# A change to a kernel

A Trainium2 kernel in raw Bass. Each change is traced through the code before it is run; then its result is given, and at the end why.

## The inputs

From the reference program:

~~~python
D_MODEL = 1024
BATCH = 1
SEQ = 1024
DEPTH = 1
DEC_BATCH = 8
DEC_SEQ = 4
PAST_LEN = 8192
PAGE_SIZE = 128
EPS = 1e-6
R_WIDTH = D_MODEL
R_HEAD = 64
R_HEADS = R_WIDTH // R_HEAD
R_DECAY_LORA = 64
R_AAA_LORA = 64
R_GATE_LORA = 128
R_COLS = 3 * R_WIDTH + R_DECAY_LORA + R_AAA_LORA + R_GATE_LORA
R_LN_EPS = 64e-5
S5_WIDTH = D_MODEL
S5_GROUP = 16
S5_GROUPS = S5_WIDTH // S5_GROUP
S5_STATE = 64
M_WIDTH = 2 * D_MODEL
M_HEAD = 64
M_HEADS = M_WIDTH // M_HEAD
M_GROUPS = 4
M_HPG = M_HEADS // M_GROUPS
M_STATE = 128
M_CONV = 4
M_CONV_DIM = M_WIDTH + 2 * M_GROUPS * M_STATE
SSD_CHUNK = 128
MEM_LEN = 256
XA_HEADS = 4
XA_HEAD_DIM = D_MODEL // XA_HEADS
D_FF = 4 * D_MODEL
N_BRANCH = 3
IN_SIZES = (N_BRANCH * D_MODEL, R_COLS, S5_WIDTH, M_WIDTH, M_CONV_DIM, M_HEADS)
IN_COLS = sum(IN_SIZES)
kernel_name = 'hybrid_rwkv7_s5_ssd_memxattn_step'
~~~

The reference program's inputs, by name, type and shape:

~~~text
x_prompt: float32 [1, 1024, 1024]
x_sample: float32 [8, 4, 1024]
cache_mem_k: float32 [1, 8, 256, 4, 256]
cache_mem_v: float32 [1, 8, 256, 4, 256]
state_rwkv: float32 [1, 8, 16, 64, 64]
state_rwkv_shift: float32 [1, 8, 3328]
state_s5_re: float32 [1, 8, 64, 64]
state_s5_im: float32 [1, 8, 64, 64]
state_conv: float32 [1, 8, 3, 3072]
state_ssm: float32 [1, 8, 32, 64, 128]
mem_prompt: float32 [1, 256, 1024]
norm_mix_pre: float32 [1, 1024]
norm_mix_post: float32 [1, 1024]
norm_xa_pre: float32 [1, 1024]
norm_xa_post: float32 [1, 1024]
norm_mlp_pre: float32 [1, 1024]
norm_mlp_post: float32 [1, 1024]
norm_mem: float32 [1, 1024]
w_in: float32 [1, 1024, 12576]
w_out: float32 [1, 1024, 1024]
rwkv_mu: float32 [1, 3328]
rwkv_w0: float32 [1, 1024]
rwkv_w2: float32 [1, 64, 1024]
rwkv_a0: float32 [1, 1024]
rwkv_a2: float32 [1, 64, 1024]
rwkv_g2: float32 [1, 128, 1024]
rwkv_k_k: float32 [1, 1024]
rwkv_k_a: float32 [1, 1024]
rwkv_r_k: float32 [1, 16, 64]
rwkv_ln_w: float32 [1, 1024]
rwkv_ln_b: float32 [1, 1024]
w_out_rwkv: float32 [1, 1024, 1024]
s5_a_re: float32 [1, 64, 64]
s5_a_im: float32 [1, 64, 64]
s5_log_dt: float32 [1, 64]
s5_b_re: float32 [1, 64, 64, 16]
s5_b_im: float32 [1, 64, 64, 16]
s5_c_re: float32 [1, 64, 16, 64]
s5_c_im: float32 [1, 64, 16, 64]
s5_d: float32 [1, 1024]
s5_w_glu: float32 [1, 1024, 1024]
w_out_s5: float32 [1, 1024, 1024]
m_conv_w: float32 [1, 4, 3072]
m_conv_b: float32 [1, 3072]
m_dt_bias: float32 [1, 32]
m_a_log: float32 [1, 32]
m_d: float32 [1, 32]
m_norm: float32 [1, 2048]
w_out_mamba: float32 [1, 2048, 1024]
xa_wq: float32 [1, 1024, 1024]
xa_wk: float32 [1, 1024, 1024]
xa_wv: float32 [1, 1024, 1024]
xa_wo: float32 [1, 1024, 1024]
mlp_w1: float32 [1, 1024, 4096]
mlp_w2: float32 [1, 4096, 1024]
~~~

## The kernel

This version passes the check below. Parts that the changes do not touch are left out, as marked.

~~~python
from contextlib import ExitStack
import concourse.bass as bass
from concourse import mybir
F32 = mybir.dt.float32
F32R = mybir.dt.float32r
I32 = mybir.dt.int32
ACT = mybir.ActivationFunctionType
ALU = mybir.AluOpType
AX = mybir.AxisListType
P = 128
D = 1024
KD = D // P
# ... lines 13 to 51 left out
    def __init__(self, k, ctx, name, tiles=KD):
# ... lines 53 to 98 left out
    while any(t is not None for t in due):
# ... lines 100 to 110 left out
        S = lambda n: k.keep(f"pw_{n}")
# ... lines 112 to 122 left out
        self.first, self.last, self.pace = self.edges[part], self.edges[part + 1], pace
        return self
    def at(self, b, c=0.0):
# ... lines 126 to 224 left out
        S = lambda n: k.sem(f"s5u_{n}")
# ... lines 226 to 305 left out
        S = lambda n: k.sem(f"s5p_{n}")
        self.rows_in, self.b_in, self.c_in, self.stated, self.d_in = S("rows_in"), S("b_in"), S("c_in"), S("states_in"), S("d_in")
        self.turned, self.turned_off, self.reduced, self.sines, self.spread = S("turned"), S("turned_off"), S("reduced"), S("sines"), S("spread")
        def sb(name, shape):
            return ctx.enter_context(k.nc.sbuf_tensor(f"s5p_{name}", shape, F32))
# ... lines 311 to 470 left out
        self.k, self.v, self.nc, self.at = k, v, k.nc, at
        S = lambda n: k.sem(f"s5w_{n}")
# ... lines 473 to 511 left out
        k, v, nc, bank = self.k, self.v, self.nc, self.k.bank[5]
# ... lines 513 to 535 left out
        v, bank, activation = self.v, self.k.bank[5], self.nc.scalar.activation
# ... lines 537 to 560 left out
class S5Scan:
    def __init__(self, k, v, at):
        self.k, self.v, self.nc, self.at = k, v, k.nc, at
        S = lambda n: k.sem(f"s5s_{n}")
        (self.sam_in, self.u_turned, self.s_turned, self.u_off, self.s_off, self.driven, self.s_driven, self.drive_off, self.s_drive_off, self.ys_done, self.ys_off,
         self.scanned, self.y_done, self.y_off) = (S(n) for n in ("sam_in", "u_turned", "s_turned", "u_off", "s_off", "driven", "s_driven", "drive_off", "s_drive_off",
# ... lines 567 to 571 left out
    def sync(self, sp):
        k, v = self.k, self.v
        for z in range(ZS):
# ... lines 575 to 578 left out
            sp.dma_start(v.U[:, s, :], k.u_dram[:, z, :]).then_inc(self.u_in[s], 16)
# ... lines 580 to 598 left out
    def tensor(self, pe, weights):
        k, v, nc, bank = self.k, self.v, self.nc, self.k.bank
        for z in range(ZS):
            s, q0 = z % 2, z * QP
            uT, ca, wb, toep = v.uT, v.ca[:, s], v.wb[:, s], v.toep[:, s]
            for i in range(2):
# ... lines 605 to 609 left out
                for j in range(4):
                    g = 4 * i + j
                    last = nc.tensor.transpose(bank[i][:, j * P:(j + 1) * P], v.U[:, s, g * P:(g + 1) * P], k.ident[:, :])
# ... lines 613 to 615 left out
            if z:
                pe.wait_ge(self.s_off, z)
# ... lines 618 to 622 left out
            pe.wait_ge(self.u_off, 2 * (z + 1))
            pe.wait_ge(self.s_off, z + 1)
# ... lines 625 to 665 left out
            for i in range(2):
                yield self.at(z, 0.62 + 0.05 * i)
                pe.wait_ge(self.y_off, 2 * (z + 1))
                for j in range(4):
                    t = 4 * i + j
                    last = nc.tensor.transpose(bank[i][:, j * P:(j + 1) * P], v.U[:, s, t * P:(t + 1) * P], k.ident[:, :])
# ... lines 672 to 686 left out
    def scalar(self, act):
        v, bank, activation = self.v, self.k.bank, self.nc.scalar.activation
        for z in range(ZS):
            s = z % 2
            for i in range(2):
# ... lines 692 to 695 left out
                activation(v.uT[:, 4 * i:4 * i + 4, 0:P], bank[i][:, :].rearrange("p (g n) -> p g n", g=4), ACT.Copy).then_inc(self.u_off, 1)
            yield self.at(z, 0.07)
            act.wait_ge(self.s_turned, z + 1)
            activation(v.uT[:, :, P:144], bank[4][:, 0:P].rearrange("p (g n) -> p g n", g=ZG), ACT.Copy).then_inc(self.s_off, 1)
# ... lines 700 to 707 left out
            for i in range(2):
                yield self.at(z, 0.53 + 0.05 * i)
                act.wait_ge(self.y_done, 2 * z + i + 1)
                activation(v.U[:, s, :].rearrange("b (t q h c) -> b t q h c", t=Q5, h=2, c=GC)[:, :, :, i, :],
# ... lines 712 to 762 left out
    def vector(self, dve):
        k, v, nc, tt, bank = self.k, self.v, self.nc, self.nc.vector.tensor_tensor, self.k.bank
        A, B, G, c, s = v.A, v.B, v.G, v.rc[:, :, :], v.rs[:, :, :]
        er, ei = [bank[2 + ri][:, :].rearrange("p (q n) -> p q n", q=QP) for ri in range(2)]
        for z in range(ZS):
# ... lines 768 to 775 left out
            tt(G[:, 0], A[:, :, :], B[:, :, :], ALU.add)
# ... lines 777 to 781 left out
            tt(G[:, 1], A[:, :, :], B[:, :, :], ALU.subtract)
            for ri in range(2):
                yield self.at(z, 0.23 + 0.02 * ri)
                dve.drain()
                for q in range(QP):
                    nc.vector.tensor_tensor_scan(out=G[:, ri, q, :], data0=v.mag8[:, q0 + q:q0 + q + 1].broadcast_to([P, P]), data1=G[:, ri, q, :], initial=0.0,
# ... lines 788 to 790 left out
            tt(A[:, :, :], G[:, 0], c, ALU.mult)
            tt(B[:, :, :], G[:, 1], s, ALU.mult)
# ... lines 793 to 798 left out
            tt(A[:, :, :], G[:, 0], s, ALU.mult)
            tt(B[:, :, :], G[:, 1], c, ALU.mult)
# ... lines 801 to 810 left out
            for ri, (x, y, o) in enumerate(((hr, hi, ALU.subtract), (hi, hr, ALU.add))):
# ... lines 812 to 815 left out
                dve.wait_ge(self.s_off, z + 1)
# ... lines 817 to 833 left out
def project_and_s5(k, pair, columns):
    nc = k.nc
    v = Kernel()
    with ExitStack() as ctx:
        def sb(name, shape):
            return ctx.enter_context(nc.sbuf_tensor(f"s5_{name}", shape, F32))
# ... lines 840 to 859 left out
        v.U, v.uT, v.rc, v.rs, v.G = sb("U", [P, 2, ZG * P]), sb("uT", [P, ZG, 144]), sb("rc", [P, QP, P]), sb("rs", [P, QP, P]), sb("G", [P, 2, QP, P])
        v.A, v.B, v.ta_, v.tb_ = sb("A", [P, QP, P]), sb("B", [P, QP, P]), sb("ta", [P, QP * 64]), sb("tb", [P, QP * 64])
        v.ab, v.tmp, v.ca, v.wb = sb("ab", [P, 2, QP, 8, GC]), sb("tmp", [P, QP, 9, GC]), sb("ca", [P, 2, 2, QP, 9, GC]), sb("wb", [P, 2, 2, QP, P])
        v.yr, v.pw2, v.sa, v.sb = sb("yr", [NB, TS, P]), sb("pw2", [P, 4, QP]), sb("sa", [P, NB, QP]), sb("sb", [P, NB, QP])
        period = 78.0
        at = lambda z, part: (0.65 + z + part) * period
# ... lines 866 to 886 left out
RC = 64
RN = SEQ // RC
KAPPA = 0.6065306597126334
BATCH = 4
class RwkvMasks:
    def __init__(self, k, v, room):
        self.k, self.v, self.nc = k, v, k.nc
        self.within, self.cross, self.strict = [room[:, i * P:(i + 1) * P] for i in range(3)]
        self.ones_made, self.kept = k.sem("rm_ones"), k.sem("rm_kept")
    def vector(self, dve):
        nc, v, k = self.nc, self.v, self.k
        yield 0
        for t in (self.within, self.cross, self.strict, v.reset[:, :]):
            nc.vector.memset(t, 1.0)
        dve.drain()
        nc.vector.memset(v.reset[:, 0:RW:RC], 0.0)
        nc.vector.memset(v.ex[:, :, 0:1], 1.0)
        dve.drain().then_inc(self.ones_made, 1)
        nc.vector.tensor_scalar(v.rest[:, 0:24], k.col["rwkv_mu"][:, 0:24], -1.0, 1.0, ALU.mult, ALU.add)
        nc.vector.tensor_scalar(v.rest[:, 24:32], k.col["rwkv_k_a"], -1.0, 1.0, ALU.mult, ALU.add)
        for h in HEADS:
            nc.vector.tensor_copy(v.eye[h, :], k.ident[h, h])
            nc.vector.tensor_copy(v.ones[h, :], k.ones64[h, h])
            nc.vector.scalar_tensor_tensor(out=v.centre[h, :], in0=k.ones64[h, h], scalar=-1.0 / 64, in1=k.ident[h, h], op0=ALU.mult, op1=ALU.add)
            nc.vector.tensor_copy(v.m_a[h, RC:2 * RC], k.upper[h, h])
            nc.vector.tensor_copy(v.m_k[h, RC:2 * RC], k.upper[h, h])
        yield 12
        dve.wait_ge(self.kept, 1)
        for h in HEADS:
            nc.vector.tensor_copy(v.m_a[h, 0:RC], self.within[h, h])
            nc.vector.tensor_copy(v.m_k[h, 0:RC], self.strict[h, h])
            nc.vector.tensor_copy(v.m_cross[h, :], self.cross[h, h])
        dve.drain()
    def pool(self, pool):
        def keep(at, pattern, base, mult):
            pool.affine_select(out=at, in_=at, compare_op=ALU.is_ge, fill=0.0, base=base, pattern=pattern, channel_multiplier=mult)
            return pool.drain()
        def blocks(t):
            return t.rearrange("p (a c) -> p a c", c=16)
        yield 1
        pool.wait_ge(self.ones_made, 1)
        keep(blocks(self.within), [[-16, 8], [0, 16]], 0, 1)
        keep(blocks(self.within), [[16, 8], [0, 16]], 15, -1)
        keep(self.within, [[1, P]], -1, -1)
        keep(blocks(self.cross), [[16, 8], [0, 16]], -1, -1)
        keep(self.strict, [[1, P]], -1, -1).then_inc(self.kept, 1)
class RwkvLora:
    def __init__(self, k, v, raw, d):
        self.k, self.v, self.nc, self.raw, self.d = k, v, k.nc, raw, d
        self.in_, self.mixed = [k.sem(f"rl_in{i}") for i in range(2)], k.sem("rl_mixed")
    def sync(self, sp):
        yield 0
        for i in range(2):
            sp.dma_start(self.raw[:, i, 1:1 + SEQ], self.k.proj[(24 + i) * P:(25 + i) * P, 0:SEQ]).then_inc(self.in_[i], 16)
    def vector(self, dve):
        nc, v, raw, d = self.nc, self.v, self.raw, self.d
        yield 10
        nc.vector.memset(raw[:, :, 0:1], 0.0)
        for i in range(2):
            dve.wait_ge(self.in_[i], 16)
            dve.drain()
            nc.vector.tensor_tensor(d[:, i, :], raw[:, i, 0:SEQ], raw[:, i, 1:1 + SEQ], ALU.subtract)
            dve.drain()
            mu = self.k.col["rwkv_mu"][:, 24 + i:25 + i]
            nc.vector.scalar_tensor_tensor(out=v.lora[:, i, :], in0=d[:, i, :], scalar=mu, in1=raw[:, i, 1:1 + SEQ], op0=ALU.mult, op1=ALU.add).then_inc(self.mixed, 1)
    def scalar(self, act):
        v, nc = self.v, self.nc
        yield 11
        act.wait_ge(self.mixed, 1)
        nc.scalar.activation(v.lora[0:64, 0, :], v.lora[0:64, 0, :], ACT.Tanh)
        act.wait_ge(self.mixed, 2)
        nc.scalar.activation(v.lora[:, 1, :], v.lora[:, 1, :], ACT.Sigmoid)
RW = RC * 8
ROUNDS = 2 * RP
# ... lines 961 to 967 stand in the diff
    return r * EACH[who] + sum(who in w for _, w in INVERSION[:s + 1])
def heads(mm, out, weights, x, **flags):
    mm(out[0:64, :], weights[0:64, :], x[0:64, :], **flags)
    return mm(out[64:128, :], weights[64:128, :], x[64:128, :], **flags)
def swapped(mm, out, weights, x, **flags):
    mm(out[64:128, :], weights[0:64, :], x[0:64, :], **flags)
    return mm(out[0:64, :], weights[64:128, :], x[64:128, :], **flags)
class Prepare:
    def __init__(self, k, v):
        self.k, self.v, self.nc = k, v, k.nc
        S = lambda n: k.sem(f"rp_{n}")
        self.in_, self.lw, self.w_sig, self.la, self.a_ready, self.mixed, self.k_sq, self.k_sum = (
            S("in"), S("lw"), S("w_sig"), S("la"), S("a_ready"), S("mixed"), S("k_sq"), S("k_sum"))
        self.zeroed, self.scaled, self.a_scaled = S("zeroed"), S("scaled"), S("a_scaled")
        self.k_rs, self.cum, self.decays, self.bon, self.bon_sum, self.bon_off, self.mats = (
            S("k_rs"), S("cum"), S("decays"), S("bon"), S("bon_sum"), S("bon_off"), S("mats"))
    def sync(self, sp, r):
        if r >= ROUNDS:
            return
        if r >= 1:
            sp.wait_ge(self.mixed, 3 * r)
        j, n = divmod(r, 2)
        for i in range(3):
            row = (i * 8 + j) * P
            if n == 0:
                sp.dma_start(self.v.raw[:, i, 1:1 + RW], self.k.proj[row:row + P, 0:RW]).then_inc(self.in_, 16)
            else:
                sp.dma_start(self.v.raw[:, i, :], self.k.proj[row:row + P, RW - 1:2 * RW]).then_inc(self.in_, 16)
    def tensor(self, pe, r, slot, gated):
        if not 0 <= r < ROUNDS:
            return
        k, v, bank = self.k, self.v, self.k.bank[7]
        j, n = divmod(r, 2)
        at, T = slice(n * RW, (n + 1) * RW), v.T
        if slot == 0:
            if r >= 1:
                pe.wait_ge(self.bon_off, r)
            if r >= 4:
                pe.wait_ge(gated, r - 3)
            for h in range(2):
                last = self.nc.tensor.matmul(bank[HEADS[h], :], v.w2a2[0:64, j * P + 64 * h:j * P + 64 * h + 64], v.lora[0:64, 0, at], start=True, stop=True)
            last.then_inc(self.lw, 1)
        elif slot == 2:
            pe.wait_ge(self.w_sig, r + 1)
            for h in range(2):
                last = self.nc.tensor.matmul(bank[HEADS[h], :], v.w2a2[64:128, j * P + 64 * h:j * P + 64 * h + 64], v.lora[64:128, 0, at], start=True, stop=True)
            last.then_inc(self.la, 1)
        elif slot == 6:
            pe.wait_ge(self.a_ready, r + 1)
            pe.wait_ge(self.k_sq, r + 1)
            heads(self.nc.tensor.matmul, bank, v.ones, T[5], start=True, stop=True).then_inc(self.k_sum, 1)
        elif slot == 12:
            pe.wait_ge(self.k_rs, r + 1)
            pe.wait_ge(self.bon, r + 1)
            heads(self.nc.tensor.matmul, bank, v.ones, T[6], start=True, stop=True).then_inc(self.bon_sum, 1)
    def scalar(self, act, r, slot):
        if not 0 <= r < ROUNDS:
            return
        k, v, bank, activation = self.k, self.v, self.k.bank[7], self.nc.scalar.activation
        j, T = r // 2, v.T
        if slot < 3:
            i = (1, 0, 2)[slot]
            if slot == 0:
                if r >= 1:
                    act.wait_ge(self.mats, r)
                act.wait_ge(self.in_, 48 * (r + 1))
                act.wait_ge(self.zeroed, r // 2 + 1)
            activation((T[1], T[6], T[7])[i], v.raw[:, i, 0:RW], ACT.Copy, scale=k.col["rwkv_mu"][:, i * 8 + j:i * 8 + j + 1]).then_inc(self.scaled, 1)
# ... lines 1036 to 1058 left out
    def vector(self, dve, r, slot, read):
# ... lines 1060 to 1065 left out
        D, V = (T[5], T[6], T[7]), v.V[:, x, :, :].rearrange("p c t -> p (c t)")
# ... lines 1067 to 1069 left out
        elif slot in (3, 4, 5):
            i = (1, 0, 2)[slot - 3]
            dve.wait_ge(self.scaled, 3 * r + slot - 2)
            if i == 2 and r >= 3:
                dve.wait_ge(read, 8 * (r - 2))
            stt(out=V if i == 2 else pm[:, i, :], in0=raw[:, i, 1:1 + RW], scalar=v.rest[:, i * 8 + j:i * 8 + j + 1], in1=(T[1], D[1], D[2])[i],
# ... lines 1076 to 1086 left out
            dve.drain()
            stt(out=T[6], in0=pm[:, 0, :], scalar=col["rwkv_r_k"][:, j:j + 1], in1=T[7], op0=ALU.mult, op1=ALU.mult).then_inc(self.bon, 1)
        elif slot == 11:
            dve.wait_ge(self.k_rs, r + 1)
            dve.wait_ge(self.decays, r + 1)
            stt(out=T[1], in0=pm[:, 1, :], scalar=col["rwkv_k_k"][:, j:j + 1], in1=T[5], op0=ALU.mult, op1=ALU.mult)
        elif slot == 12:
            tt(T[2], T[2], T[4], ALU.mult)
        elif slot == 13:
            dve.wait_ge(self.bon_sum, r + 1)
            tt(v.bonus[:, r % 4, :], k.bank[7][:, :], V, ALU.mult).then_inc(self.bon_off, 1)
        elif slot == 14:
            if r >= 3:
                dve.wait_ge(read, 8 * (r - 2))
            tt(v.AR[:, x, :, RC:2 * RC], chunked(pm[:, 0, :]), v.ex[:, :, 1:1 + RC], ALU.mult)
        elif slot == 15:
            self.nc.vector.tensor_copy(v.PC[:, x, :], v.ex[:, :, RC])
            dve.drain()
        elif slot == 16:
            stt(out=v.AR[:, x, :, 0:RC], in0=chunked(T[1]), scalar=-1.0, in1=v.ex[:, :, 0:RC], op0=ALU.mult, op1=ALU.mult)
        elif slot == 17:
            tt(v.B[:, x, :, :], chunked(T[1]), chunked(T[2]), ALU.mult)
        elif slot == 18:
            tt(v.K[:, x, :, :], chunked(T[7]), chunked(T[4]), ALU.mult)
            dve.drain().then_inc(self.mats, 1)
class Invert:
    def __init__(self, k, v):
        self.k, self.v, self.nc = k, v, k.nc
        self.pes, self.vs, self.as_ = [[k.sem(f"ri_{e}{p}") for p in range(2)] for e in ("pe", "dve", "act")]
    def banks(self, p):
        return self.k.bank[3 + 2 * p], self.k.bank[4 + 2 * p]
    def tensor(self, pe, r, slot, mats):
        if not 0 <= r < ROUNDS or slot not in STEPS:
            return
        mm, k, v = self.nc.tensor.matmul, self.k, self.v
        s, p = STEPS[slot]
        step, x, z, w = INVERSION[s][0], v.inv[p], r % 3, r % 2
        b0, b1 = self.banks(p)
        if slot == 0:
            pe.wait_ge(mats, r + 1)
        done_v, done_a = (evacuated(r, s - 1, "v"), evacuated(r, s - 1, "a")) if s else (r * EACH["v"], r * EACH["a"])
        if done_v:
            pe.wait_ge(self.vs[p], done_v)
        if done_a:
            pe.wait_ge(self.as_[p], done_a)
        for i in range(BATCH):
            c, q, q2 = p * BATCH + i, slice(i * RC, (i + 1) * RC), slice(2 * i * RC, 2 * (i + 1) * RC)
            AR, B, K, V, A = v.AR[:, z, c, :], v.B[:, z, c, :], v.K[:, z, c, :], v.V[:, z, c, :], v.ABR[:, w, c, 0:RC]
            if step == "gram":
                heads(mm, b0[:, q2], B, AR, start=True, stop=True)
                last = swapped(mm, b1[:, q2], K, AR, start=True, stop=True)
            elif step == "rows_kb":
                swapped(mm, b0[:, q], K, v.eye, start=True, stop=True)
                last = heads(mm, b1[:, q], B, v.eye, start=True, stop=True)
            elif step == "rows_vd":
                swapped(mm, b0[:, q], V, v.eye, start=True, stop=True)
                last = heads(mm, b1[:, q], A, v.eye, start=True, stop=True)
            elif step == "square":
                heads(mm, b0[:, q], A, x.D[:, i, :], start=True, stop=True)
                last = heads(mm, b1[:, q], x.D[:, i, :], A, start=True, stop=True)
            elif step == "fourth":
                heads(mm, b0[:, q2], x.A2[:, i, :], x.DY[:, i, :], start=True, stop=True)
                last = heads(mm, b1[:, q], x.DY[:, i, 0:RC], x.A2[:, i, :], start=True, stop=True)
            elif step == "eighth":
                heads(mm, b0[:, q], x.A4[:, i, :], x.X[:, i, :], start=True, stop=True)
                last = heads(mm, b1[:, q], x.D4[:, i, :], x.A4[:, i, :], start=True, stop=True)
            elif step == "by8":
                last = heads(mm, b0[:, q], x.A8[:, i, :], x.X[:, i, :], start=True, stop=True)
# ... lines 1155 to 1163 stand in the diff
            return
        s, p = STEPS[slot]
        if "v" not in INVERSION[s][1]:
            return
        tt, copy, v = self.nc.vector.tensor_tensor, self.nc.vector.tensor_copy, self.v
        step, x, w, c = INVERSION[s][0], v.inv[p], r % 2, slice(p * BATCH, (p + 1) * BATCH)
        b0, b1 = self.banks(p)
        view = lambda bank: bank[:, 0:BATCH * RC].rearrange("p (i n) -> p i n", n=RC)
        wide = lambda bank: bank[:, :].rearrange("p (i n) -> p i n", n=2 * RC)
        mask = lambda m: m[:, :].unsqueeze(1).broadcast_to([P, BATCH, m.shape[1]])
        N = v.N[:, w, c, :]
        if slot == 0 and r >= 2:
            dve.wait_ge(read, 8 * (r - 1))
        if step == "square":
            dve.wait_ge(self.as_[p], evacuated(r, s - 1, "a"))
            tt(x.DY[:, :, RC:2 * RC], x.D[:, :, :], mask(v.eye), ALU.add)
        dve.wait_ge(self.pes[p], r * len(INVERSION) + s + 1)
        if step == "gram":
            tt(v.ABR[:, w, c, :], wide(b0), mask(v.m_a), ALU.mult)
            tt(x.O[:, :, :], wide(b0)[:, :, 0:RC], mask(v.m_cross), ALU.mult)
            last = tt(v.KX[:, w, c, :], wide(b1), mask(v.m_k), ALU.mult)
        elif step == "square":
            last = copy(x.DY[:, :, 0:RC], view(b0))
        elif step == "fourth":
            copy(x.D4[:, :, :], wide(b0)[:, :, 0:RC])
            dve.wait_ge(self.vs[p], evacuated(r, s - 1, "v"))
            last = tt(x.X[:, :, :], wide(b0)[:, :, RC:2 * RC], x.DY[:, :, RC:2 * RC], ALU.add)
        elif step in ("eighth", "by8"):
            dve.wait_ge(self.vs[p], evacuated(r, s - 1, "v"))
            last = tt(x.X[:, :, :], view(b0), x.X[:, :, :], ALU.add)
        elif step == "turn":
            last = copy(x.F[:, :, :], view(b0))
        else:
            dve.wait_ge(self.as_[p], evacuated(r, s - 1, "a"))
            last = tt(N, view(b1 if step == "cross2" else b0), x.G[:, :, :], ALU.add)
        last.then_inc(self.vs[p], 1)
    def scalar(self, act, r, slot):
        if not 0 <= r < ROUNDS or slot not in STEPS:
            return
        s, p = STEPS[slot]
        if "a" not in INVERSION[s][1]:
            return
        v = self.v
        step, x, c = INVERSION[s][0], v.inv[p], slice(p * BATCH, (p + 1) * BATCH)
        b0, b1 = self.banks(p)
        copy = lambda dst, bank: self.nc.scalar.activation(dst, bank[:, 0:BATCH * RC].rearrange("p (i n) -> p i n", n=RC), ACT.Copy)
        act.wait_ge(self.pes[p], r * len(INVERSION) + s + 1)
        if step == "rows_kb":
            copy(v.K[:, r % 3, c, :], b0)
            last = copy(v.B[:, r % 3, c, :], b1)
        elif step == "rows_vd":
            copy(x.D[:, :, :], b1)
            last = copy(v.V[:, r % 3, c, :], b0)
        elif step == "square":
            last = copy(x.A2[:, :, :], b1)
        elif step == "fourth":
# ... lines 1220 to 1236 stand in the diff
        return n - n // 16
    def tensor(self, pe, r, slot, vs, as_):
        if not 0 <= r < ROUNDS:
            return
        mm, v, w, z = self.nc.tensor.matmul, self.v, r % 2, r % 3
        both, state, out = self.k.bank[0], self.k.bank[1], self.k.bank[2]
        c, sub = divmod(slot, 3)
        n = 8 * r + c
        if c < 8:
            o, ST = out[:, c * RC:(c + 1) * RC], v.ST[:, c % 2, :]
            AR, B, K, V, N, KX, BR = v.AR[:, z, c, :], v.B[:, z, c, :], v.K[:, z, c, :], v.V[:, z, c, :], v.N[:, w, c, :], v.KX[:, w, c, :], v.ABR[:, w, c, RC:2 * RC]
            if sub == 0:
                if c == 0:
                    for p in range(2):
                        pe.wait_ge(vs[p], (r + 1) * EACH["v"])
                        pe.wait_ge(as_[p], (r + 1) * EACH["a"])
# ... lines 1253 to 1270 stand in the diff
                    pe.wait_ge(self.st_mm, self.carried(n))
# ... lines 1272 to 1284 stand in the diff
    def vector(self, dve, r, slot):
        if not 0 <= r < ROUNDS:
# ... lines 1287 to 1302 stand in the diff
            if r % 2:
                act.wait_ge(self.turned, r // 2 + 1)
                if r >= 2:
                    act.wait_ge(self.out, 32 * (r // 2))
                self.nc.scalar.activation(v.SO[:, :], self.k.bank[1][:, 0:RC], ACT.Copy).then_inc(self.t_off, 1)
            act.wait_ge(self.read, 8 * r + 8)
            if r >= 2:
                act.wait_ge(stored[r % 2], 16 * (r // 2))
            self.nc.scalar.activation(v.y[:, r % 2, :], self.k.bank[2][:, :], ACT.Copy).then_inc(self.y_off, 1)
    def sync(self, sp, r):
        if not 0 <= r < ROUNDS or r % 2 == 0:
            return
        j = r // 2
        sp.wait_ge(self.t_off, j + 1)
        for h in range(2):
            at = slice(64 * h, 64 * h + 64)
            sp.dma_start(self.k.out["rwkv_prompt"][0, 0, 2 * j + h], self.v.SO[at, :]).then_inc(self.out, 16)
class Finish:
    def __init__(self, k, v):
        self.k, self.v, self.nc = k, v, k.nc
        S = lambda n: k.sem(f"rf_{n}")
        self.summed, self.centred, self.squared, self.varsum, self.logged, self.rstd, self.gate, self.gated, self.stored = (
            S("summed"), S("centred"), S("squared"), S("varsum"), S("logged"), S("rstd"), S("gate"), S("gated"), [S("stored0"), S("stored1")])
    def tensor(self, pe, r, slot, bon_off, y_off):
        if not 0 <= r < ROUNDS:
            return
        k, v, bank = self.k, self.v, self.k.bank[7]
        j, n = divmod(r, 2)
        if slot == 15:
            pe.wait_ge(bon_off, min(ROUNDS, r + 4))
            if r:
                pe.wait_ge(self.gated, r)
            pe.wait_ge(y_off, r + 1)
            heads(self.nc.tensor.matmul, bank, v.centre, v.y[:, r % 2, :], start=True, stop=True).then_inc(self.summed, 1)
        elif slot == 19:
            pe.wait_ge(self.centred, r + 1)
            pe.wait_ge(self.squared, r + 1)
            heads(self.nc.tensor.matmul, bank, v.ones, v.F[0], start=True, stop=True).then_inc(self.varsum, 1)
        elif slot == 23:
            pe.wait_ge(self.logged, r + 1)
            self.nc.tensor.matmul(bank[:, :], v.g2[:, j * P:(j + 1) * P], v.lora[:, 1, n * RW:(n + 1) * RW], start=True, stop=True).then_inc(self.gate, 1)
    def vector(self, dve, r, slot):
        if not 0 <= r < ROUNDS:
            return
        k, v, bank = self.k, self.v, self.k.bank[7]
        tt, ts, stt = self.nc.vector.tensor_tensor, self.nc.vector.tensor_scalar, self.nc.vector.scalar_tensor_tensor
        j, y = r // 2, v.y[:, r % 2, :]
        if slot == 22:
            dve.wait_ge(self.rstd, r + 1)
            dve.wait_ge(self.centred, r + 1)
            stt(out=y, in0=y, scalar=k.col["rwkv_ln_w"][:, j:j + 1], in1=v.F[1], op0=ALU.mult, op1=ALU.mult)
        elif slot == 24:
            dve.drain()
            stt(out=y, in0=y, scalar=k.col["rwkv_ln_b"][:, j:j + 1], in1=v.bonus[:, r % 4, :], op0=ALU.add, op1=ALU.add)
        elif slot == 26:
            dve.wait_ge(self.gate, r + 1)
            dve.drain()
            tt(y, y, bank[:, :], ALU.mult).then_inc(self.gated, 1)
    def scalar(self, act, r, slot):
        if not 0 <= r < ROUNDS:
            return
        v = self.v
        if slot == 17:
            act.wait_ge(self.summed, r + 1)
            self.nc.scalar.activation(v.F[0], self.k.bank[7][:, :], ACT.Square).then_inc(self.squared, 1)
            self.nc.scalar.activation(v.y[:, r % 2, :], self.k.bank[7][:, :], ACT.Copy).then_inc(self.centred, 1)
        elif slot == 20:
            act.wait_ge(self.varsum, r + 1)
            if r:
                act.wait_ge(self.gated, r)
            self.nc.scalar.activation(v.F[1], self.k.bank[7][:, :], ACT.Ln, bias=self.k.eps[:, 2:3], scale=1.0 / 64).then_inc(self.logged, 1)
            act.wait_ge(self.logged, r + 1)
            self.nc.scalar.activation(v.F[1], v.F[1], ACT.Exp, scale=-0.5).then_inc(self.rstd, 1)
# ... lines 1376 to 1381 left out
def rwkv_rounds(k, v, prepare):
    nc = k.nc
    invert, scan, finish = Invert(k, v), Scan(k, v), Finish(k, v)
    with nc.Block() as block:
# ... lines 1386 to 1403 left out
        def _(dve):
            for q in range(-1, ROUNDS + 2):
                for slot in range(SLOTS):
                    invert.vector(dve, q, slot, scan.read)
                    scan.vector(dve, q - 1, slot)
                    prepare.vector(dve, q + 1, slot, scan.read)
# ... lines 1410 to 1420 left out
        self.W, self.x, self.kind, self.dst, self.gate, self.prev, self.after = W, x, kind, dst, gate, prev, after
class Sums:
    def __init__(self, k, ctx, tag, pair, inputs, jobs, banks, pace, columns):
        self.k, self.nc, self.pair, self.inputs, self.jobs, self.banks, self.pace, self.columns = k, k.nc, pair, inputs, jobs, banks, pace, columns
        self.base = len(columns.blocks)
        S = lambda n: k.sem(f"{tag}_{n}")
        two = lambda n: [S(f"{n}{s}") for s in range(2)]
# ... lines 1428 to 1433 left out
        def sb(name, shape, dtype):
            return ctx.enter_context(k.nc.sbuf_tensor(f"{tag}_{name}", shape, dtype))
# ... lines 1436 to 1443 left out
    def at(self, b, c=0.0):
# ... lines 1445 to 1461 left out
        for i, (src, after) in enumerate(self.inputs):
# ... lines 1463 to 1490 left out
    def store(self, act):
        for b, j in enumerate(self.jobs):
            yield self.at(b + 1, 0.3 if j.kind == "copy" else 1.8)
# ... lines 1494 to 1561 left out
    def evacuate_scalar(self, act):
        n = len(self.banks)
        for b, j in enumerate(self.jobs):
            if j.kind not in ("copy", "sigmoid"):
# ... lines 1566 to 1574 left out
            act.drain().then_inc(self.done if j.kind == "copy" else self.sig, 1)
    def evacuate_vector(self, dve):
        tt, n, sig = self.nc.vector.tensor_tensor, len(self.banks), 0
        for b, j in enumerate(self.jobs):
            if j.kind == "copy":
# ... lines 1580 to 1602 left out
class RwkvSamples:
    RECUR, TOKEN, FINISH = 80, 76, 396
    def __init__(self, k, v, region, small, begun, tails):
        self.k, self.v, self.nc, self.begun, self.tails = k, v, k.nc, begun, tails
        S = lambda n: k.sem(f"rx_{n}")
# ... lines 1608 to 1620 left out
        N = 64
        self.st, self.tmp, self.sw = [region[:, 4096 * i:4096 * (i + 1)].rearrange("p (i j) -> p i j", j=N) for i in range(3)]
        self.vt = region[:, 12288:12288 + TS * 6 * N].rearrange("p (t a n) -> p t a n", t=TS, a=6)
        self.yv = region[:, 13824:13824 + TS * N].rearrange("p (t n) -> p t n", t=TS)
        self.sa = region[:, 14080:14080 + N]
# ... lines 1626 to 1663 left out
    def tensor(self, pe):
        k, v, nc, bank = self.k, self.v, self.nc, self.k.bank
        T, W = self.T, RP * NS
# ... lines 1667 to 1753 left out
    def vector(self, dve):
        k, nc, T, W, bank = self.k, self.nc, self.T, RP * NS, self.k.bank
# ... lines 1756 to 1805 left out
        N = 64
        st, tmp, sw, vt = self.st, self.tmp, self.sw, self.vt
        Q = N // 4
        row = lambda t, a: vt[:, t, a, :].unsqueeze(1).broadcast_to([P, Q, N])
        colv = lambda x: x.unsqueeze(2).broadcast_to([P, Q, N])
# ... lines 1811 to 1879 left out
        S = lambda n: k.sem(f"tail_{n}")
# ... lines 1881 to 1904 left out
        sp.wait_ge(self.out, 16 * (3 + NB))
    def tensor(self, pe, mixed):
        for i, (a, n) in enumerate(self.groups):
            yield self.at(i)
            if i == 0:
                pe.wait_ge(self.in_, 32)
            if i == 1:
                pe.wait_ge(mixed, 1)
            if i >= 2:
                pe.wait_ge(self.copied, i - 1)
            for q in range(n):
                last = self.nc.tensor.transpose(self.k.bank[(3, 0)[i % 2]][0:TAIL, q * P:(q + 1) * P], self.tile[:, a + q, :], self.k.ident[:, :])
            last.then_inc(self.turned, 1)
    def vector(self, dve):
        for i, (a, n) in enumerate(self.groups):
            yield self.at(i) + 0.7
            dve.wait_ge(self.turned, i + 1)
            if i == self.shifts:
                dve.wait_ge(self.out, 32)
            c = a if a < RT else a - RT
            self.nc.vector.tensor_copy(self.rows[:, c * P:(c + n) * P], self.k.bank[(3, 0)[i % 2]][0:TAIL, 0:n * P]).then_inc(self.copied, 1)
def branch_sums(k, v, columns):
    nc, w = k.nc, k.w
    block = lambda W, b: W[:, b * P:(b + 1) * P]
    wm, wg, ws = w["w_out_mamba"][0], w["s5_w_glu"][0], w["w_out_s5"][0]
    gates = k.gates.rearrange("(g a p) t -> g a p t", g=3, p=P)
    jobs = [Job(block(wm[0:D], b), 0, "copy", k.m_dram[:, b, :]) for b in range(KD)]
    jobs += [Job(block(wg, b), 1, "sigmoid", k.glu_dram[:, b, :], prev=k.s5_dram[:, b, :]) for b in range(KD)]
    jobs += [Job(block(wm[D:MW], b), 2, "add_gate", k.m_dram[:, b, :], gate=gates[2, b], prev=k.m_dram[:, b, :], after=b) for b in range(KD)]
    jobs += [Job(block(ws, b), 3, "gate_add", k.m_dram[:, b, :], gate=gates[1, b], prev=k.m_dram[:, b, :], after=2 * KD + b) for b in range(KD)]
    inputs = [(k.ym_dram[:, 0:KD, :], ()), (k.s5_dram, ()), (k.ym_dram[:, KD:MZ, :], ()), (k.glu_dram, (2 * KD - 2, 2 * KD - 1))]
    with ExitStack() as ctx:
        pair = Pair(k, ctx, "sum_x")
        region = ctx.enter_context(nc.sbuf_tensor("sum_region", [P, 14144], F32))
        sums = Sums(k, ctx, "sum", pair, inputs, jobs, k.bank[4:8], 13.0, columns)
        late = 12.0
        tails = Tails(k, region, sums.x_lo)
        samples = RwkvSamples(k, v, region, sums.spare, sums.x_lo, tails)
        with nc.Block() as block:
            @block.sync
            def _(sp):
                weave(sums.load_x(sp), sums.weights(sp), sums.previous(sp), sums.gates(sp), later(samples.store(sp), late))
            @block.gpsimd
            def _(pool):
                weave(later(samples.sync(pool), late), tails.sync(pool))
            @block.tensor
            def _(pe):
                weave(sums.multiply(pe), later(samples.tensor(pe), late), tails.tensor(pe, samples.mixed))
            @block.scalar
            def _(act):
                weave(sums.high(act), sums.x_high(act), sums.evacuate_scalar(act), sums.store(act), later(samples.scalar(act), late))
            @block.vector
            def _(dve):
                weave(sums.low(dve), sums.x_low(dve), sums.evacuate_vector(dve), later(samples.vector(dve), late), tails.vector(dve))
    release_kept(k)
def rwkv(k, v):
    nc = k.nc
    with ExitStack() as ctx:
        def sb(name, shape):
            return ctx.enter_context(nc.sbuf_tensor(f"r_{name}", shape, F32))
        v.lora = sb("lora", [P, 2, SEQ])
        v.m_a, v.m_k, v.m_cross, v.eye, v.ones = sb("m_a", [P, 2 * RC]), sb("m_k", [P, 2 * RC]), sb("m_cross", [P, RC]), sb("eye", [P, RC]), sb("ones", [P, RC])
        v.centre = sb("centre", [P, RC])
        v.reset, v.rest = sb("reset", [P, RW]), sb("rest", [P, 32])
        v.AR, v.B, v.K, v.V = sb("AR", [P, 3, 8, 2 * RC]), sb("B", [P, 3, 8, RC]), sb("K", [P, 3, 8, RC]), sb("V", [P, 3, 8, RC])
        r0, r1 = k.ring[:, 0, :], k.ring[:, 1, :]
        v.N = r0[:, 0:1024].rearrange("p (w c n) -> p w c n", w=2, n=RC)
        v.ABR = r0[:, 1024:3072].rearrange("p (w c n) -> p w c n", w=2, n=2 * RC)
# ... lines 1973 to 1979 stand in the diff
        v.T = [work[:, i, :] for i in range(8)]
        v.inv = []
        for p in range(2):
            x = Kernel()
            m = sb(f"inv{p}", [P, 11, BATCH, RC])
            x.O, x.D, x.A2, x.A4, x.D4, x.A8, x.X, x.F, x.G = [m[:, i, :, :] for i in range(9)]
            x.DY = m[:, 9:11, :, :].rearrange("p a b n -> p (a b n)").rearrange("p (i n) -> p i n", n=2 * RC)
            v.inv.append(x)
        flat = m[:, :, :, :].rearrange("p a b n -> p (a b n)")
        d = work[:, 0:4, :].rearrange("p (a b) t -> p a (b t)", a=2)
        masks, lora = RwkvMasks(k, v, work[:, 4, :]), RwkvLora(k, v, flat[:, 0:2 * (1 + SEQ)].rearrange("p (a t) -> p a t", a=2), d)
        prepare = Prepare(k, v)
        with nc.Block() as block:
            @block.sync
            def _(sp):
                weave(lora.sync(sp))
                prepare.sync(sp, 0)
            @block.gpsimd
            def _(pool):
                weave(masks.pool(pool))
            @block.vector
            def _(dve):
                weave(masks.vector(dve), lora.vector(dve))
            @block.scalar
            def _(act):
                weave(lora.scalar(act))
        rwkv_rounds(k, v, prepare)
GH = 8
CH = SEQ // P
class MambaSteps:
    def __init__(self, k, m):
        self.k, self.m, self.nc = k, m, k.nc
        S = lambda n: k.sem(f"mdt_{n}")
        (self.loaded, self.dt_in, self.made, self.expd, self.logd, self.summed, self.scanned, self.decayed, self.weighed, self.turned, self.masks, self.endd,
         self.acum_out, self.off, self.d_in) = (S(n) for n in ("loaded", "dt_in", "made", "exp", "log", "summed", "scanned", "decayed", "weighed", "turned",
                                                               "masks", "endd", "acum_out", "off", "d_in"))
    def sync(self, sp):
        k, m = self.k, self.m
        yield 0
        for i, n in enumerate(("m_dt_bias", "m_a_log", "m_d")):
            sp.dma_start(m.hv[:, i:i + 1], k.w[n][0].rearrange("(h a) -> h a", a=1)).then_inc(self.loaded, 16)
        sp.dma_start(m.dtT, k.dt_dram).then_inc(self.dt_in, 16)
        yield 25
        sp.wait_ge(self.scanned, 1)
        sp.dma_start(k.acum_dram, m.acum).then_inc(self.acum_out, 16)
    def pool(self, pool):
        m = self.m
        yield 2
        pool.wait_ge(self.masks, 1)
        for first, pattern, base, mult in ((True, [[-TS, NB], [0, TS]], 0, 1), (False, [[TS, NB], [0, TS]], TS - 1, -1),
                                           (False, [[TS, NB], [1, TS]], 0, -1)):
            v = m.causal[:, :].rearrange("s (b t) -> s b t", t=TS)
            pool.affine_select(out=v, in_=v, compare_op=ALU.is_ge, fill=0.0, base=base, pattern=pattern, channel_multiplier=mult)
            pool.drain()
        for pattern, base, mult in (([[-TS, NB]], 0, 1), ([[TS, NB]], TS - 1, -1)):
            pool.affine_select(out=m.mine[:, :], in_=m.mine[:, :], compare_op=ALU.is_ge, fill=0.0, base=base, pattern=pattern,
                               channel_multiplier=mult)
            pool.drain()
        pool.engine_nop().then_inc(self.made, 1)
    def vector(self, dve):
        k, m, nc = self.k, self.m, self.nc
        tt = nc.vector.tensor_tensor
        t0, t1, ac, asm = m.t0, m.t1, m.acum[:, 0:SEQ].rearrange("h (c t) -> h c t", t=P), m.acum[:, SEQ:NT].rearrange("h (b t) -> h b t", t=TS)
        yield 1
        for t in (m.causal[:, :], m.mine[:, :]):
            nc.vector.memset(t, 1.0)
        dve.drain().then_inc(self.masks, 1)
        nc.vector.memset(m.reset, 1.0)
# ... lines 2048 to 2134 left out
        S = lambda n: k.sem(f"ms_{n}")
# ... lines 2136 to 2181 left out
        cv, bank = m.cv, k.bank
# ... lines 2183 to 2266 left out
        tt, cw, pad, bank = nc.vector.tensor_tensor, k.col["m_conv_w"], m.pad, k.bank
# ... lines 2268 to 2359 left out
        def sb(name, shape):
            return ctx.enter_context(nc.sbuf_tensor(f"m1_{name}", shape, F32))
# ... lines 2362 to 2395 left out
class MambaGroups:
    ORDER = (4, 5, 0, 1, 2, 3)
    CONV = (0.8, 1.6, 3.0, 4.0, 5.0, 6.0)
    N = 4 * CH
    def __init__(self, k, m, period, first):
        self.k, self.m, self.nc, self.period, self.first = k, m, k.nc, period, first
        S = lambda n: k.sem(f"mg_{n}")
        two = lambda n: [S(f"{n}{s}") for s in range(2)]
# ... lines 2404 to 2411 left out
    def at(self, n, part=0.0):
# ... lines 2413 to 2416 left out
    def end(self):
        return self.at(self.N, 5)
# ... lines 2419 to 2429 left out
    def load_decays(self, sp):
        for n in range(self.N):
# ... lines 2432 to 2458 left out
    def rows_tensor(self, pe):
        k, m, nc = self.k, self.m, self.nc
        for n in range(self.N):
# ... lines 2462 to 2473 left out
    def chunk_tensor(self, pe):
        k, m, nc = self.k, self.m, self.nc
        for n in range(self.N):
# ... lines 2477 to 2515 left out
    def conv_vector(self, dve):
# ... lines 2517 to 2520 left out
        for ci in range(24):
# ... lines 2522 to 2525 left out
            step = 0.2 if g else 0.1
# ... lines 2527 to 2536 left out
            for t in range(1, 4):
                yield self.conv_at(ci) + step * t * self.period
# ... lines 2539 to 2542 left out
    def rows_vector(self, dve):
        k, m, tt = self.k, self.m, self.nc.vector.tensor_tensor
        for n in range(self.N):
# ... lines 2546 to 2556 left out
    def chunk_vector(self, dve):
# ... lines 2558 to 2565 left out
        for n in range(self.N):
# ... lines 2567 to 2578 left out
            if n + 1 < self.N:
# ... lines 2580 to 2622 left out
    def chunk_scalar(self, act):
        k, m, activation = self.k, self.m, self.nc.scalar.activation
        for n in range(self.N):
# ... lines 2626 to 2668 left out
    def grow_pool(self, pool):
        m = self.m
        for n in range(self.N):
# ... lines 2672 to 2681 left out
        def sb(name, shape):
            return ctx.enter_context(nc.sbuf_tensor(f"m2_{name}", shape, F32))
# ... lines 2684 to 2715 left out
    columns = Columns(k, pair, parts, [k.w["w_out_mamba"][0][0:D, b * P:(b + 1) * P] for b in range(2)], split, k.bank[6:8])
    project_and_s5(k, pair, columns)
    with ExitStack() as ctx:
        def sb(name, shape):
            return ctx.enter_context(nc.sbuf_tensor(f"m_{name}", shape, F32))
# ... lines 2721 to 2741 left out
        S = lambda n: k.sem(f"bp_{n}")
# ... lines 2743 to 2796 left out
        S = lambda n: k.sem(f"bg_{n}")
# ... lines 2798 to 2877 left out
        S = lambda n: k.sem(f"bn_{n}")
# ... lines 2879 to 2985 left out
class PromptAttention:
    def __init__(self, k, products, work, region):
        self.k, self.nc, self.pr, self.times, self.pair, self.work = k, k.nc, products, products.times, products.pair, work
        S = lambda n: k.sem(f"pa_{n}")
# ... lines 2990 to 2997 left out
        self.tiles = [(0, 0), (0, 1), (1, 0), (1, 1), (1, 2), (2, 0), (2, 1), (2, 2)]
        T = self.times.start
        step = (34.0, 29.0, 18.0)
        self.start = [T[7 + p] + 2 + step[p] * i for p, i in self.tiles]
# ... lines 3002 to 3020 left out
        nc, bank = self.nc, self.k.bank
# ... lines 3022 to 3056 left out
        nc, bank, scale = self.nc, self.k.bank, 256 ** -0.5
# ... lines 3058 to 3088 left out
        nc, bank, scale = self.nc, self.k.bank, 256 ** -0.5
# ... lines 3090 to 3107 left out
        S = lambda n: k.sem(f"sa_{n}")
# ... lines 3109 to 3112 left out
        at = 7192
# ... lines 3114 to 3148 left out
        nc, bank = self.nc, self.k.bank
# ... lines 3150 to 3254 left out
class BackMlp:
# ... lines 3256 to 3258 left out
        S = lambda n: k.sem(f"ml_{n}")
# ... lines 3260 to 3270 left out
        self.visits, self.hidden_at, self.last_split, at, hv, n, ups = [], {}, {}, self.times.start[12], 0, 0, 0
# ... lines 3272 to 3292 left out
        self.of = [v for v in self.visits for _ in range(v.halves)]
        self.tiles = [(f, i) for f, c in enumerate(self.FINAL) for i in range(3)]
# ... lines 3295 to 3455 left out
    def turn(self, pe):
        for n, f, i, g, t, size, at in self.turns():
# ... lines 3458 to 3465 left out
        for n, f, i, g, t, size, at in self.turns():
# ... lines 3467 to 3474 left out
        for n, f, i, g, t, size, at in self.turns():
# ... lines 3476 to 3483 left out
def back(k, pair):
    nc, w = k.nc, k.w
    with ExitStack() as ctx:
        def sb(name, shape):
            return ctx.enter_context(nc.sbuf_tensor(f"b_{name}", shape, F32))
# ... lines 3489 to 3508 left out
        with nc.Block() as block:
# ... lines 3510 to 3516 left out
            def _(pe):
                weave(products.multiply(pe, ready), norms.tensor(pe), norms.tensor2(pe), prompt.tensor(pe), samples.tensor(pe), samples.probs_tensor(pe),
                      mlp.multiply(pe), mlp.sums(pe), mlp.turn(pe))
# ... lines 3520 to 3534 left out
        S = lambda n: k.sem(f"ft_{n}")
# ... lines 3536 to 3539 left out
        def sb(name, shape):
            return ctx.enter_context(k.nc.sbuf_tensor(f"ft_{name}", shape, F32))
# ... lines 3542 to 3561 left out
        transpose, bank = self.nc.tensor.transpose, self.k.bank
# ... lines 3563 to 3649 left out
        S = lambda n: k.sem(f"fm_{n}")
# ... lines 3651 to 3653 left out
        def sb(name, shape):
            return ctx.enter_context(k.nc.sbuf_tensor(f"fm_{name}", shape, F32))
# ... lines 3656 to 3690 left out
        nc, bank = self.nc, self.k.bank
# ... lines 3692 to 3723 left out
        nc, bank = self.nc, self.k.bank
# ... lines 3725 to 3735 left out
        nc, bank = self.nc, self.k.bank
# ... lines 3737 to 3790 left out
    def act(name, scope, tiles=KD):
# ... lines 3792 to 3812 left out
        def sb(name, shape):
            return ctx.enter_context(nc.sbuf_tensor(name, shape, F32))
# ... lines 3815 to 3819 left out
        k.bank = [ctx.enter_context(nc.psum_tensor(f"bank{i}", [P, 512], F32)) for i in range(8)]
# ... lines 3821 to 3876 left out
        outs[name] = nc.dram_tensor(f"out_{name}_dram", shape, _mybir.dt.from_np(_np.dtype("float32")), kind="ExternalOutput").ap()
# ... lines 3878 to 3880 left out
~~~

## The check

Each version is built for the chip and then run in the instruction-level simulator with its race detector on. The run must end, and the outputs must be finite and agree with the reference within bounds. A version can fail by a data race, a semaphore race, a deadlock, NaN or inf, wrong values, a read of memory that it has not written, or a refusal by the build. The simulator fills memory that was never written with NaN and refuses most reads of bytes that still belong to an earlier tile.

## Change 1, to the kernel above

~~~diff
--- before.py
+++ after.py
@@ -961,7 +961,7 @@
 SLOTS = 28
 HEADS = (slice(0, 64), slice(64, 128))
 INVERSION = [("gram", "v"), ("rows_kb", "a"), ("rows_vd", "a"), ("square", "va"), ("fourth", "va"), ("eighth", "va"), ("by8", "v"),
-             ("turn", "va"), ("cross1", "v"), ("cross2", "v"), ("cross3", "v")]
+             ("turn", "va"), ("cross1", "va"), ("cross2", "va"), ("cross3", "v"), ("through", "a")]
 STEPS = {p + (0 if s == 0 else 2 * s + 1): (s, p) for s in range(len(INVERSION)) for p in range(2)}
 EACH = {w: sum(w in who for _, who in INVERSION) for w in "va"}
 def evacuated(r, s, who):
@@ -1155,9 +1155,16 @@
             elif step == "turn":
                 heads(mm, b0[:, q], x.O[:, i, :], x.X[:, i, :], start=True, stop=True)
                 last = heads(mm, b1[:, q], x.X[:, i, :], v.eye, start=True, stop=True)
+            elif step == "cross1":
+                heads(mm, b0[:, q], x.F[:, i, :], x.G[:, i, :], start=True, stop=True)
+                last = heads(mm, b1[:, q], AR[:, 0:RC], v.eye, start=True, stop=True)
+            elif step == "cross2":
+                heads(mm, b1[:, q], x.F[:, i, :], v.N[:, w, c, :], start=True, stop=True)
+                last = swapped(mm, b0[:, q], v.KX[:, w, c, 0:RC], V, start=True, stop=True)
+            elif step == "cross3":
+                last = heads(mm, b0[:, q], x.F[:, i, :], v.N[:, w, c, :], start=True, stop=True)
             else:
-                y = x.G[:, i, :] if step == "cross1" else v.N[:, w, c, :]
-                last = heads(mm, (b1 if step == "cross2" else b0)[:, q], x.F[:, i, :], y, start=True, stop=True)
+                last = heads(mm, b1[:, q], x.A2[:, i, :], v.N[:, w, c, :], start=True, stop=True)
         last.then_inc(self.pes[p], 1)
     def vector(self, dve, r, slot, read):
         if not 0 <= r < ROUNDS or slot not in STEPS:
@@ -1220,17 +1227,22 @@
             last = copy(x.A4[:, :, :], b1)
         elif step == "eighth":
             last = copy(x.A8[:, :, :], b1)
+        elif step == "turn":
+            last = copy(x.G[:, :, :], b1)
+        elif step == "cross1":
+            last = copy(x.A2[:, :, :], b1)
+        elif step == "cross2":
+            last = copy(v.KX[:, r % 2, c, 0:RC], b0)
         else:
-            last = copy(x.G[:, :, :], b1)
+            last = copy(v.AR[:, r % 3, c, 0:RC], b1)
         last.then_inc(self.as_[p], 1)
 class Scan:
     def __init__(self, k, v):
         self.k, self.v, self.nc = k, v, k.nc
         S = lambda n: k.sem(f"rs_{n}")
-        self.r_mm, self.r_off, self.u_mm, self.u_off, self.s_mm, self.s_off, self.read = (
-            S("r_mm"), S("r_off"), S("u_mm"), S("u_off"), S("s_mm"), S("s_off"), S("read"))
+        self.u_mm, self.u_off, self.s_mm, self.s_off, self.read = S("u_mm"), S("u_off"), S("s_mm"), S("s_off"), S("read")
         self.y_off, self.turned, self.t_off, self.out = S("y_off"), S("turned"), S("t_off"), S("out")
-        self.kx_mm, self.vk_mm, self.st_mm, self.kv_mm = S("kx_mm"), S("vk_mm"), S("st_mm"), S("kv_mm")
+        self.vk_mm, self.st_mm, self.kv_mm = S("vk_mm"), S("st_mm"), S("kv_mm")
     def updates(self, r, c):
         return r * 8 + c
     def carried(self, n):
@@ -1253,18 +1265,15 @@
                     if r:
                         pe.wait_ge(self.y_off, r)
                 if n % 16 == 0:
-                    swapped(mm, both[:, 0:RC], KX[:, 0:RC], V, start=True, stop=True).then_inc(self.r_mm, 1)
+                    heads(mm, both[:, 0:RC], N, KX[:, 0:RC], start=True, stop=True).then_inc(self.u_mm, 1)
                 else:
                     if c == 0:
-                        swapped(mm, both[:, 0:RC], KX[:, 0:RC], V, start=True, stop=False).then_inc(self.kx_mm, 1)
+                        heads(mm, both[:, 0:RC], N, KX[:, 0:RC], start=True, stop=False)
                     pe.wait_ge(self.s_off, self.updates(r, c))
-                    pe.wait_ge(self.kx_mm, self.carried(n))
-                    heads(mm, both[:, 0:RC], AR[:, 0:RC], ST, start=False, stop=True).then_inc(self.r_mm, 1)
+                    heads(mm, both[:, 0:RC], AR[:, 0:RC], ST, start=False, stop=True).then_inc(self.u_mm, 1)
                     heads(mm, state[:, 0:RC], v.eye, ST, start=True, stop=False).then_inc(self.st_mm, 1)
                 swapped(mm, o, V, KX[:, RC:2 * RC], start=True, stop=False).then_inc(self.vk_mm, 1)
             elif sub == 1:
-                pe.wait_ge(self.r_off, n + 1)
-                heads(mm, both[:, 0:RC], N, v.R, start=True, stop=True).then_inc(self.u_mm, 1)
                 pe.wait_ge(self.vk_mm, n + 1)
                 if n % 16:
                     heads(mm, o, ST, AR[:, RC:2 * RC], start=False, stop=False)
@@ -1272,13 +1281,12 @@
                 elif r:
                     pe.wait_ge(self.t_off, r // 2)
                 swapped(mm, state[:, 0:RC], K, V, start=n % 16 == 0, stop=False).then_inc(self.kv_mm, 1)
-            else:
                 pe.wait_ge(self.u_off, n + 1)
                 pe.wait_ge(self.kv_mm, n + 1)
                 heads(mm, state[:, 0:RC], B, v.U, start=False, stop=True).then_inc(self.s_mm, 1)
                 heads(mm, o, v.U, BR, start=False, stop=True).then_inc(self.read, 1)
                 if c < 7:
-                    swapped(mm, both[:, 0:RC], v.KX[:, w, c + 1, 0:RC], v.V[:, z, c + 1, :], start=True, stop=False).then_inc(self.kx_mm, 1)
+                    heads(mm, both[:, 0:RC], v.N[:, w, c + 1, :], v.KX[:, w, c + 1, 0:RC], start=True, stop=False)
         elif slot == 24 and w:
             pe.wait_ge(self.s_off, self.updates(r, 8))
             heads(mm, state[:, 0:RC], v.ST[:, 0, :], v.eye, start=True, stop=True).then_inc(self.turned, 1)
@@ -1287,16 +1295,13 @@
             return
         v, c, sub = self.v, slot // 3, slot % 3
         if c < 8 and sub == 0:
-            dve.wait_ge(self.r_mm, 8 * r + c + 1)
-            self.nc.vector.tensor_copy(v.R[:, :], self.k.bank[0][:, 0:RC]).then_inc(self.r_off, 1)
+            dve.wait_ge(self.u_mm, 8 * r + c + 1)
+            self.nc.vector.tensor_copy(v.U[:, :], self.k.bank[0][:, 0:RC]).then_inc(self.u_off, 1)
     def scalar(self, act, r, slot, stored):
         if not 0 <= r < ROUNDS:
             return
         v, c, sub = self.v, slot // 3, slot % 3
         if c < 8 and sub == 1:
-            act.wait_ge(self.u_mm, 8 * r + c + 1)
-            self.nc.scalar.activation(v.U[:, :], self.k.bank[0][:, 0:RC], ACT.Copy).then_inc(self.u_off, 1)
-        elif c < 8 and sub == 2:
             act.wait_ge(self.s_mm, 8 * r + c + 1)
             self.nc.scalar.activation(v.ST[:, (c + 1) % 2, :], self.k.bank[1][:, 0:RC], ACT.Copy, scale=v.PC[:, r % 3, c:c + 1]).then_inc(self.s_off, 1)
         elif slot == 24:
@@ -1973,7 +1978,7 @@
         v.F = [r0[:, 3072:3584], r0[:, 3584:4096]]
         v.KX = r1[:, 0:2048].rearrange("p (w c n) -> p w c n", w=2, n=2 * RC)
         v.y = r1[:, 3072:4096].rearrange("p (w t) -> p w t", w=2)
-        v.PC, v.ST, v.R, v.U, v.SO = sb("PC", [P, 3, 8]), sb("ST", [P, 2, RC]), sb("R", [P, RC]), sb("U", [P, RC]), sb("SO", [P, RC])
+        v.PC, v.ST, v.U, v.SO = sb("PC", [P, 3, 8]), sb("ST", [P, 2, RC]), sb("U", [P, RC]), sb("SO", [P, RC])
         v.ex = sb("ex", [P, 8, 1 + RC])
         v.bonus, v.raw, v.pm = sb("bonus", [P, 4, RW]), sb("raw", [P, 3, 1 + RW]), sb("pm", [P, 2, RW])
         work = sb("work", [P, 8, RW])
~~~

### Trace

1. Hunks in order.
- INVERSION: "cross1" and "cross2" become "va"; ("through", "a") is added. Length 12; EACH["v"] = 9; EACH["a"] = 9 (was 6). STEPS gains slots 23, 24.
- Invert.tensor: cross1 adds AR[:, 0:RC] transposed into b1; cross2 adds swapped KX.T@V into b0; through writes A2.T@N into b1.
- Invert.scalar: cross1 copies b1 to x.A2; cross2 copies b0 to v.KX[:, r%2, c, 0:RC]; through copies b1 to v.AR[:, r%3, c, 0:RC].
- Scan.__init__: r_mm, r_off, kx_mm are removed.
- Scan.tensor sub 0: the group in bank[0] is N.T@KX plus AR.T@ST and increments u_mm; the kx_mm wait goes.
- sub 1: the r_off wait and N.T@R go.
- The old sub 2 merges into sub 1; the prefetch becomes N.T@KX of chunk c+1, with no increment.
- Scan.vector copies bank[0] to v.U; Scan.scalar loses the U copy, and its ST copy moves to sub 1.
- v.R is removed.

2. Slots and counts. s = 11 gives slots 23 and 24, below SLOTS = 28. Vector counts within a round: gram 1, square 2, fourth 3, eighth 4, by8 5, turn 6, cross1 7, cross2 8, cross3 9. Scalar counts: rows_kb 1, rows_vd 2, square 3, fourth 4, eighth 5, turn 6, cross1 7, cross2 8, through 9. Every "a" step reaches `last.then_inc(self.as_[p], 1)`, and Invert.vector returns early for "through". The scan waits `(r + 1) * EACH` = 9, 18, ... 144 at r = 15, which both engines reach. `pes[p]` rises 12 per round, matching `len(INVERSION)`.

3. Algebra. The old U was N.T@(kv + AR0.T@ST), with kv = swapped(KX0, V). New: cross2 stores kv in KX0; cross1 stores A2 = AR0.T; through stores A2.T@N = AR0@N in AR0. The scan forms N.T@kv + (AR0@N).T@ST, which is the same. At through, PE has waited for vs count 9 (cross3), so N is final. `heads` keeps each result on its input's partition half, as N.T@R did. All blocks are 64×64 per half, fp32 in SBUF.

4. Invert banks and buffers. Vector reads b0 at cross1, b1 at cross2 and b0 at cross3; scalar reads b1, b0, then b1 at through. The two engines never share a bank in one step. PE waits for both counts of step s−1 before writing.
- x.A2 was last read by PE at fourth, and scalar waits on pes for cross1.
- KX0 is read by PE at cross2 before pes rises. Vector's gram write precedes it through vs.
- AR0 is read by PE at gram and cross1, both before through.
- The next writers are gram of round r+2 (`read ≥ 8*(r-1)`) and Prepare of round r+3 (slot 14, `read ≥ 8*(r-2)`). Both follow the scan of round r, which followed `as_`.
- The added scalar increments change vector's waits to as_ ≥ 6, 7, 8 for cross1..3; all are issued earlier on scalar.

5. Deadlock? Per chunk: PE sub 0 raises u_mm; vector (slot 3c) raises u_off; PE sub 1 raises s_mm; scalar (slot 3c+1) raises s_off; for c < 7 PE waits for it at slot 3c+3. u_mm rises once per n in either branch, so n = 0 gives 1, n = 1 gives 2 and n = 127 gives 128. Each wait is met by an instruction of an earlier or the same slot whose own producers come earlier. The PE and scalar loops are left out; the vector loop shows invert, then scan, then prepare. Scalar's slot 24 holds through (p = 1), which needs only PE slot 24, itself waiting on vector slot 22 and scalar slot 20. No cycle appears in the printed lines.

6. bank[0] against vector. The prefetch in sub 1 follows `pe.wait_ge(self.u_off, n + 1)`, so the read of chunk n is done. At c = 0 the write follows u_off ≥ 8r from c = 7. v.U is rewritten after u_mm n+2, which follows PE's reads of U on the PE queue. The matmul that raises it at c ≥ 1 follows `s_off`, hence s_mm, but not `read`. The old code had the same shape through r_mm and r_off, with u_mm raised later on PE; here the cover is completion order of matmuls, examined next.

7. The removed kx_mm wait. The passing code waits on a PE semaphore at specific points of accumulation groups: kx_mm between `swapped(... start=True)` and `heads(... start=False)`; vk_mm between swapped V@KX and heads; st_mm between heads and swapped; kv_mm between swapped and heads. It puts no increment on `heads(mm, o, ST, ...)` for the `heads(mm, o, v.U, BR, ...)` that follows in its group. The pattern is a change of row tile on the same output partitions. The Trainium skill, "PSUM — Partial Sum Buffer", states that different row tiles may not write one bank × quadrant at once, and software must order them. In the new group both parts are `heads`: out[0:64] comes from rows 0:64 twice, and out[64:128] from rows 64:128 twice. The row tile is unchanged per quadrant, so the removed wait guarded a pairing that no longer exists. The skill, "TensorE: Matmul & The Clock Gate", states that matmuls start and end in program order, which orders accumulation and also the U read of step 6.

8. Other row-tile pairings.
- bank[0] is now written by `heads` only within the scan.
- cross2 b0: swapped, following cross1's heads in b0, with vs ≥ 7 between them. The four batches all use swapped. cross3's heads follow as_ ≥ 8.
- b1 at cross1, cross2 and through: heads throughout, with waits between steps.
- o in bank[2]: chunk c ends with heads (`read`), and chunk c+1 starts with swapped into the same bank. For c ≥ 1 the `s_off` wait covers s_mm, issued just before the `read` matmul, not that matmul itself. Between them lie the prefetch, two further heads pairs and a cross-engine round trip through scalar. These lines are unchanged in relative order; the old code's extra kx_mm wait, raised after `read`, did formally cover this pair, and it is now gone.

9. Following step 8. At n = 0: `heads(o0, U, BR).then_inc(read)` writes bank[2] partitions 0:64 from rows 0:64. At n = 1: `swapped(mm, o, V, KX...)` writes bank[2] partitions 0:64 from rows 64:128, and 64:128 from rows 0:64, at columns 64:128. The scan's own waits on PE between them: `s_off ≥ 1` only, derived from s_mm ≥ 1, whose matmul was issued before the `read` pair. No semaphore wait observes `read` or any later PE increment. In the old code `pe.wait_ge(self.kx_mm, self.carried(n))` passed only after the prefetch, issued after the `read` pair, had completed. So two writes from different row tiles into one bank × quadrant have queue order only. The PSUM page counts disjoint columns of one bank as a collision. The invert waits placed between them on PE (vs, as_) derive from pes of earlier slots, issued before the `read` pair or, depending on the omitted loop order, in slot 3c+1 just after it. Slot 3c+3's invert step waits for step s−1 of the same p, run at slot 3c+1. If scan precedes invert on PE, that pes covers it for r < 15; the vector loop shows invert first. In the last scan round (q = 16) invert returns at once and covers nothing.

10. Weighing. Values, counts and liveness hold. The one lost ordering is the heads-to-swapped pair in bank[2], with the last round bare on every loop order. The forecast is a PSUM bank conflict reported as a race, with a pass as the alternative if the five intervening matmuls in queue order are accepted as separation.

Verdict before the run: it fails with a data race (chance of passing: 40 in 100).

### Result

The version failed with a data race.

~~~text
PsumBankConflict: PSUM bank conflict (core 0): PE WRITE(bank2) and the earlier PE WRITE(bank2) both use PSUM bank 2, partitions 64-95, and nothing orders them: the earlier instruction is PE instruction #12428 and engine PE is only synchronized with PE instructions through #12426. PSUM collision: two Tensor Engine matmuls from different row tiles (stationary operands at SBUF partitions 64 and 0, tiling mode 64x64) write the same PSUM bank quadrant (partitions 64-127 and 64-127) without ordering. The PE array runs different row tiles of one tiling mode concurrently; on trn2 this is NRT error 1004 (PSUM_COLLISION) at 4 or more fp32 columns per matmul and silently wrong sums at 1-2 columns.
Prior Instruction I-22390 :  PE Matmult out=[dt.float32@bank2_set+32768:[[512, 64], [1, 64]]] in=[dt.float32@ring_set+525376:[[8192, 64], [1, 64]], dt.float32@r_U_set+4096:[[64, 64], [1, 64]]] start_tensor_calc=False stop_tensor_calc=True tile_size=(64, 64) tile_position=(64, 64)  update:S[rs_read]++1
Current Instruction I-22419 :  PE Matmult out=[dt.float32@bank2_set+32832:[[512, 64], [1, 64]]] in=[dt.float32@ring_set+4288:[[8192, 64], [1, 64]], dt.float32@r_V_set+64:[[1536, 64], [1, 64]]] start_tensor_calc=True stop_tensor_calc=False tile_size=(64, 64) tile_position=(0, 64) 
~~~

## Trying a fix

Step 9 found it: #12428 is `heads(mm, o, v.U, BR, ...)`, chunk 0, raising `rs_read`; I-22419 is chunk 1's `swapped(mm, o, V, ...)`. The removed `kx_mm` wait supplied their order. Waiting for `self.read` there restores it and also precedes the `u_mm` increment that releases `v.U`.

~~~diff
--- before.py
+++ after.py
@@ -1271,4 +1271,5 @@
                         heads(mm, both[:, 0:RC], N, KX[:, 0:RC], start=True, stop=False)
                     pe.wait_ge(self.s_off, self.updates(r, c))
+                    pe.wait_ge(self.read, n)
                     heads(mm, both[:, 0:RC], AR[:, 0:RC], ST, start=False, stop=True).then_inc(self.u_mm, 1)
                     heads(mm, state[:, 0:RC], v.eye, ST, start=True, stop=False).then_inc(self.st_mm, 1)
~~~

Chunk n-1 brings `read` to exactly n, so its `heads` pair is complete before chunk n's `swapped` pair, in every round. At n % 16 == 0 the `y_off` wait already covers bank[2]. The counted increment was issued earlier on PE, so the wait adds no deadlock cycle. The other printed row-tile switches keep their waits. A second fault in Invert, its loop order or the numerical bounds could still show, but none was found. Chance of passing: 86 in 100.

The patched version passed the check.

The check confirms the restored order and no further fault there; the patched version was not run on a chip. The patch cures the fault and keeps the whole change. It holds back more than bank[2] needs: the `AR` and `v.eye` pairs also wait for `read`. Directly before the `swapped` pair would serve bank[2] too. At c = 0 the wait repeats what `y_off` gives.

## Why change 1 failed

The rule comes from the message and from the Trainium skill, "PSUM — Partial Sum Buffer", which agree: software must order writes from different row tiles of one tiling mode into one bank × quadrant, even on disjoint columns. Before the change, `pe.wait_ge(self.kx_mm, self.carried(n))` supplied that order.

On a chip an overlap gives error 1004; whether the intervening matmuls and the wait for scalar prevent it was not run.

The trace in hindsight. Steps 8 and 9 decided it, naming the pair and the lost `kx_mm` cover.

Step 7, "guarded a pairing that no longer exists": it also guarded bank[2], as step 8 found.

Step 6, "The old code had the same shape": the old `kx_mm` wait stood before the pair that raised `r_mm`, so at c ≥ 1 the old code did wait out the `read` pair before `v.U` was rewritten.

Step 9, "run at slot 3c+1": false at c = 0. Slot 3 is rows_kb for p = 0, whose previous step is gram at slot 0. That wait cannot cover chunks 0 to 1, the pair reported, under either loop order. Step 9's "that pes covers it for r < 15" is false at every c: with scan first on PE, the wait in slot 3c+3 is issued after that slot's `swapped` pair, and with invert first, the step it waits for is issued before the `read` pair. So these waits covered the pair in no round, not only in the last.

Step 10, "five intervening matmuls": six of the scan's own, from three `heads` pairs; matmuls of `Invert`, `Prepare` and `Finish` can add more at the slots between, as the left-out PE loop orders them.

Steps 5 and 9 rested on the left-out PE loop. The result shows the checker rejects queue order here. Step 6's reuse of `v.U` was not reported; in the patched version the `read` wait also stands ahead of the matmul that raises `u_mm`.

To carry over. When a change removes a PE wait whose increment follows PE's own matmuls, directly or through another engine, list every earlier matmul that the wait covered, in all banks and not only in its own accumulation group. Then check each later write from another row tile into the same bank × quadrant for a remaining wait.
